# A change to a kernel

A Trainium2 kernel in raw Bass. Each change is traced through the code before it is run; then its result is given, and at the end why.

## The inputs

From the reference program:

~~~python
D_MODEL = 1024
BATCH = 1
SEQ = 512
DEPTH = 2
MIX_WIDTH = D_MODEL
MLA_HEADS = 8
MLA_NOPE_DIM = 64
MLA_ROPE_DIM = 32
MLA_V_DIM = 64
MLA_Q_LORA = 384
MLA_KV_LORA = 256
MLA_WIDTH = MLA_HEADS * MLA_V_DIM
ROPE_THETA = 10000.0
Q_BLOCK = 128
CONV_CH = MIX_WIDTH - MLA_WIDTH
CONV_GROUPS = 8
CONV_K = 31
IN_COLS = MLA_Q_LORA + MLA_KV_LORA + MLA_ROPE_DIM + 2 * CONV_CH
D_FF = 2816
FFN_CONV_K = 3
EPS = 1e-6
DEPTH_2 = 1
HEAD_DIM = 64
N_HEADS = D_MODEL // HEAD_DIM
NSA_HEADS = N_HEADS // 2
SWA_HEADS = N_HEADS - NSA_HEADS
NSA_KV = 2
NSA_GROUP = NSA_HEADS // NSA_KV
SWA_KV = 2
SWA_GROUP = SWA_HEADS // SWA_KV
MIX_WIDTH_2 = (NSA_HEADS + SWA_HEADS) * HEAD_DIM
SWA_WINDOW = 128
NSA_WINDOW = 512
CMP_LEN = 32
CMP_STRIDE = 16
CMP_HIDDEN = 256
SLC_BLOCK = 64
SLC_TOPK = 16
NSA_BRANCHES = 3
BAND_QBLOCK = 128
SLC_QCHUNK = 64
CONV_WIDTH = 3
RMS_EPS = 1e-6
NEG = -1e30
BIG = 1e9
IN_WIDTH = int(sum(IN_SIZES))
IN_SPLITS = [int(v) for v in np.cumsum(IN_SIZES)[:-1]]
def setup_inputs(seed=0):
    out = dict(first_inputs(seed))
    for name, value in second_inputs(seed + 1).items():
        if name != "x":
            out[name + "_2"] = value
    return out
def setup_inputs(seed=0):
    import zlib
    import numpy as np
    out = dict(_drawn_inputs(seed))
    spreads = {}
    factors = {'g_mix': 5.745,
     'g_q': 8.0,
     'g_kv': 8.0,
     'g_conv_ln': 4.236,
     'b_conv_ln': 3.011,
     'g_ffn': 3.615,
     'b_dw_ffn': 2.997,
     'swa_sinks_2': 5.153,
     'conv_b_2': 3.495,
     'b_dw_conv': 3.233}
    for name, (base, spread) in spreads.items():
        noise = np.random.default_rng([zlib.crc32(name.encode()), seed]).standard_normal(out[name].shape)
        drawn = base * np.exp(spread * noise) if base else spread * noise
        out[name] = __import__('jax').numpy.asarray(drawn.astype(out[name].dtype))
    for name, factor in factors.items():
        out[name] = (out[name] * factor).astype(out[name].dtype)
    return out
~~~

## The kernel

This version passes the check below. Parts that the changes do not touch are left out, as marked.

~~~python
import concourse.bass as bass
from concourse import mybir
from contextlib import ExitStack, contextmanager
import numpy as np
P = 128
D, SEQ, DEPTH = 1024, 512, 2
KD = D // P
NT = SEQ // P
EPS = 1e-6
H, NOPE, ROPE, VD = 8, 64, 32, 64
HQ = NOPE + ROPE
QL, KVL = 384, 256
KQ, KKV = QL // P, KVL // P
CCH = D - H * VD
KC = CCH // P
TAPS = 31
PAD = TAPS // 2
SCALE1 = HQ ** -0.5
FF = 2816
KF = FF // P
RAW = 4
SPL = 2
SLAB = 1024
S_IN = 0
S_UQ = S_IN + 2 * KC + KQ + KKV + 1
S_UKV = S_UQ + H // 2
S_O = S_UKV + 2
S_UP = S_O + KD
S_DN = S_UP + 2 * KF
DN_K = (6, 6, 5, 5)
SLABS = S_DN + 4 * KD
GROUPS = SLABS // RAW
assert SLABS % RAW == 0 and sum(DN_K) == KF
Q_CQ = KQ
Q_CKV = Q_CQ + KKV
Q_MEAN = Q_CKV + KC - 2
Q_VAR = Q_MEAN + KC - 1
Q_O = Q_VAR + KD - 1
Q_DN = Q_O + KD + 1
SUM_IN, SUM_CQ, SUM_CKV, SUM_MEAN, SUM_LAST, SUM_VAR, SUM_FFN = range(7)
SUM_FIN, SUM_NSA = 1, 2
IN_ORDER = [("a", 0), ("g", 0), ("a", 1), ("g", 1), ("c", 0), ("c", 1), ("c", 2), ("c", 3), ("c", 4),
            ("a", 2), ("g", 2), ("a", 3), ("g", 3), ("r", 0)]
I_CQ, I_CKV = 7, 9
O_ORDER = (6, 7, 0, 1, 2, 3, 4, 5)
C_GMIX, C_GFFN, C_GQ, C_GKV, C_BCONV, C_GLN, C_BLN, C_BFFN, C_W0 = 0, 8, 16, 19, 21, 25, 29, 33, 77
C_CONV = 128
TAPS_ALONE = 8
def tap_order():
    left = {c: 0 for c in range(KC)}
    order = [(0, k) for k in range(TAPS_ALONE)]
    left[0] = TAPS_ALONE
    for c in range(1, KC):
        while left[c - 1] < TAPS:
            order += [(c - 1, left[c - 1]), (c, left[c])]
            left[c - 1], left[c] = left[c - 1] + 1, left[c] + 1
    return order + [(KC - 1, k) for k in range(left[KC - 1], TAPS)]
TAP_ORDER = tap_order()
C_W1, C_W2 = 256, 300
C_GNX = 344
LCOLS = 384
C2 = LCOLS * DEPTH
H2, HD2, KV2 = 8, 64, 2
CL, CS, CHID = 32, 16, 256
NC = (SEQ - CL) // CS + 1
# ... lines 66 to 68 left out
ROPED = [("kc", 0, 512), ("ks", 0, 768), ("kw", 0, 1024), ("kx", 0, 1816)] + \
    [("qn", j, j * HD2) for j in range(4)] + [("qx", j, 1304 + j * HD2) for j in range(4)]
T_ORDER = [("vc", 0, 640)] + ROPED
NG = 3 * H2
VG_COLS = ((0, 896, 128), (128, 1152, 128 + NG), (256 + NG, 1944, 128))
VG, VG_K = 384 + NG, 2
JS = CL // 2
NV, NCMP = KD // VG_K, 2 * JS // 4
# ... lines 77 to 79 left out
AT2 = {slab: n for n, slab in enumerate(SEQ2)}
T_BANK = (0, 1, 0, 1, 0, 1, 2, 3, 0, 1, 0, 2, 7)
S2_O = len(SEQ2)
assert sorted(SEQ2) == sorted([("t", i) for i in range(len(T_ORDER))] + [("v", i) for i in range(NV)] + [("c", i) for i in range(NCMP)])
def ring2(n):
    return sum(kind != "c" for kind, _ in SEQ2[:n]) % SPL
def before2(n):
    same = [m for m in range(n) if (SEQ2[m][0] == "c") == (SEQ2[n][0] == "c") and (SEQ2[n][0] == "c" or ring2(m) == ring2(n))]
    return same[-1] if same else 1
def banked_before(i):
    return [j for j in range(i) if T_BANK[j] == T_BANK[i]][-1:]
# ... lines 91 to 93 left out
G2 = DEPTH * GROUPS
SC_CMP, SC_SLC, SC_WIN, SC_SWA = range(4)
PAIRS = H2 // 2
def nsa_units(c):
    return [(b, c, t) for t in range(NT) for b in (SC_SLC, SC_WIN)]
def mixed_units(lead):
    nsa, swa = nsa_units(0) + nsa_units(1), [(SC_SWA, c, t) for c in range(PAIRS) for t in range(NT)]
    pairs = [unit for both in zip(swa, nsa[lead:]) for unit in both]
    return nsa[:lead] + pairs + swa[len(nsa) - lead:]
UNITS = mixed_units(4) + nsa_units(2) + nsa_units(3)
CHUNKS = [(b, c) for b, c, t in UNITS if t == NT - 1 and b != SC_SLC]
O_BANK = {chunk: 7 if chunk[0] == SC_SWA or chunk == (SC_WIN, 3) else 6 for chunk in CHUNKS}
def chunk_of(u):
    b, c, _ = UNITS[u]
    return (SC_WIN if b == SC_SLC else b, c)
def banked_ahead(u):
    mine = chunk_of(u)
    was = [chunk_of(n) for n in range(u) if O_BANK[chunk_of(n)] == O_BANK[mine] and chunk_of(n) != mine]
    return [CHUNKS.index(was[-1]) + 1] if was else []
def sink_new(u):
    return UNITS[u][0] == SC_SWA and (u < 2 or UNITS[u - 2][:2] != UNITS[u][:2])
U_MID = 4 * NT + PAIRS * NT
def keys_of(b, t):
    return (max(0, t - 1), min(2, t + 1)) if b == SC_SWA else (0, t + 1)
def first_col(b, t):
    return P if b == SC_SWA and t == 0 else 0
HALVES = [0]
for _b, _c, _t in UNITS:
    HALVES.append(HALVES[-1] + (keys_of(_b, _t)[1] + 1) // 2)
NCP = 32
K_EYE, K_CMP, K_DIAG, K_PREV, K_ROWV, K_INVF, K_TURN, K_SIGN, K_COS, K_SIN = (
    0, 128, 256, 384, 512, 637, 638, 639, 640, 1152)
assert K_DIAG == K_CMP + NT * NCP
KCOLS = 1664
class Tally:
    def __init__(self, sem, before, per):
        self.sem, self.before, self.per = sem, before, per
    def at(self, layer, n):
        return layer * self.per + (n + self.before)
class Link:
    def __init__(self, eng, sem):
        self.eng, self.sem, self.base, self.n, self.total = eng, sem, 0, 0, 0
    def __call__(self, ins):
        self.n += 1
        self.total += 1
        ins.then_inc(self.sem, 1)
        self.eng.wait_ge(self.sem, self.base + self.n)
    @contextmanager
    def loop(self, trips, per):
        outer, before = self.base + self.n, self.total
        with self.eng.Fori(0, trips) as i:
            self.base, self.n = i * per + outer, 0
            yield i
            assert self.total - before == per, (self.total - before, per)
        self.base, self.n, self.total = outer + trips * per, 0, before + trips * per
def build(nc, A, out):
    f32, f32r, bf16, i32 = mybir.dt.float32, mybir.dt.float32r, mybir.dt.bfloat16, mybir.dt.int32
    ALU, ACT, AX = mybir.AluOpType, mybir.ActivationFunctionType, mybir.AxisListType
    ctx = ExitStack()
    with ctx:
        def sb(name, shape, dt=f32):
            return ctx.enter_context(nc.sbuf_tensor(name, shape, dt))
        def sem(name):
            return ctx.enter_context(nc.semaphore(name))
        x = sb("x", [P, KD, SEQ])
        H_HI = -(-nc.sbuf_base // 32) * 32
# ... lines 160 to 191 left out
        ARENA = 88 * 1024
        A0 = -(-nc.sbuf_base // 128) * 128
        sb("arena", [P, ARENA // 4 + 32])
        def at(name, shape, off, dt=f32):
            n = int(np.prod(shape[1:])) * 4
            assert off + n <= ARENA, (name, off + n)
            return nc.alloc_sbuf_tensor_at(name, shape, dt, offset=A0 + off)
        KB = 1024
# ... lines 200 to 234 left out
        ct_all = at("ct_all", [P, NT, PAIRS, P], 38 * KB)
# ... lines 236 to 248 left out
        vcn = at("vcn", [P, KV2 * HD2], 85 * KB + 512)
# ... lines 250 to 253 left out
        bank = [ctx.enter_context(nc.psum_tensor(f"bank{i}", [P, SEQ], f32)) for i in range(8)]
        STAT = bank[7]
        VG_B = bank[4], bank[5], bank[2], bank[3]
        C_B = CT_B = bank[4], bank[5]
        S2_B = ((bank[0], bank[1]), (bank[2], bank[3]))
        S_B, T_B, O_B = ((bank[4], bank[5]), (bank[2], bank[7])), (bank[6], bank[0]), (bank[1], bank[3])
        OUT_B = ((0, 1), (2, 3), (4, 6), (0, 1))
        OUT_T = ((1, 4), (2, 5), (3, 6), (7, 8))
        UQ_B, K_B, V_B = ((0, 1), (2, 3), (4, 5), (0, 6)), (4, 2), (0, 1, 3, 6)
        raw_ready = [sem(f"raw_ready{i}") for i in range(RAW)]
        def tally(name, before=0, per=0):
            return Tally(sem(name), before, per)
        hi_ready = tally("hi_ready", 0, SLABS)
        lo_ready = tally("lo_ready", RAW, SLABS)
        slab_used = tally("slab_used", 0, SLABS)
# ... lines 269 to 305 left out
        ST, SU = H * NT, H // 2 * NT
# ... lines 307 to 342 left out
        flat_done = tally("flat_done")
# ... lines 344 to 353 left out
        def kview(ap):
            return ap.rearrange("l (k p) n -> p (l k) n", p=P)
        d_in, d_uq, d_ukv, d_o, d_up, d_dn = (kview(A[n]) for n in ("w_in", "w_uq", "w_ukv", "w_o", "w_up", "w_down"))
        d_in2, d_out2, d_up2, d_dn2 = (kview(A[n]) for n in ("w_in_2", "w_out_2", "w_up_2", "w_down_2"))
        def rows_of(ap):
            return ap.rearrange("(r c) -> r c", c=P)
        ROWS = [[] for _ in range(DEPTH + 1)]
        def put(c, src):
            assert c % P + src.shape[0] <= P
            ROWS[c // LCOLS].append((rows[c % P:c % P + src.shape[0], c // P, :], src))
        def put_pairs(c, src):
            to = rows[c % P:c % P + PAIRS, c // P, :].rearrange("r (e n) -> r e n", e=2)
            ROWS[c // LCOLS].append((to, src.rearrange("(e r n) -> r e n", e=2, r=PAIRS)))
# ... lines 367 to 383 left out
        JOINED = (S_IN + IN_ORDER.index(("c", 0)), S_O + 5)
        def slot(n0, k, n):
            return raw[:, n0 % RAW, 0:k * n].rearrange("p (k n) -> p k n", k=k)
        def parts(n0, k, n):
            return tuple(w[:, n0 % SPL, 0:k * n].rearrange("p (k n) -> p k n", k=k) for w in (w_hi, w_lo))
        def halves2(n0):
            if SEQ2[n0][0] == "c":
                return cw_hi[:, :], cw_lo[:, :]
            return tuple(w[:, ring2(n0), :] for w in (w_hi, w_lo))
        def parts2(n0, k, n):
            return tuple(w[:, 0:k * n].rearrange("p (k n) -> p k n", k=k) for w in halves2(n0))
# ... lines 395 to 414 left out
        def _(sp):
            def load(g, n0, dst, src):
                if n0 not in JOINED or isinstance(g, int):
                    sp.wait_ge(lo_ready.sem, g * RAW + (n0 + (n0 + 1 in JOINED and not isinstance(g, int)) - RAW + 1 + lo_ready.before))
                sp.dma_start(dst, src).then_inc(raw_ready[n0 % RAW], 16)
            def load_up(g, s0, i, src, k0):
                for s in range(4):
                    load(g, s0 + s, slot(s0 + s, KD, P),
                         src[:, bass.ds(k0, KD), bass.ds(i * (2 * P) + (s // 2 * P + s % 2 * FF), P)])
            def load_down(g, s0, i, src, k0):
                for s in range(8):
                    load(g, s0 + s, slot(s0 + s, DN_K[s % 4], P),
                         src[:, bass.ds(k0 + sum(DN_K[:s % 4]), DN_K[s % 4]), bass.ds(i * (2 * P) + s // 4 * P, P)])
# ... lines 428 to 461 left out
            for p, (kind, i) in enumerate(SEQ2):
# ... lines 463 to 466 left out
                if kind == "t":
# ... lines 468 to 472 left out
                    sp.dma_start(slot(p, KD, P)[:, :, HD2:P], d_in2[:, :, c + PAIRS * HD2:c + (PAIRS + 1) * HD2])\
                        .then_inc(q2_ready[i - (len(T_ORDER) - 2 * PAIRS)], 16)
                elif kind == "v":
                    to, of = slot(p, VG_K, VG), d_in2[:, i * VG_K:(i + 1) * VG_K, :]
# ... lines 477 to 484 left out
            for n, (k0, j) in enumerate([(PAIRS, j) for j in range(4)] + [(0, m // 2) for m in O_ORDER[::2]]):
                to = slot(S2_O + n, PAIRS, 2 * P)
                of = A["w_out_2"][0].rearrange("(z e c p) n -> z e p c n", z=2, e=2, c=PAIRS)[k0 // PAIRS]
                load(G2, S2_O + n, to[0:HD2, :, :], of[0, :, :, j * 2 * P:(j + 1) * 2 * P])
                sp.dma_start(to[HD2:P, :, :], of[1, :, :, j * 2 * P:(j + 1) * 2 * P]).then_inc(o2_ready[n], 16)
            with sp.Fori(0, KF // 2) as i:
                load_up(i + G2, S2_UP, i, d_up2, 0)
# ... lines 492 to 499 left out
        def _(pe):
            mm = nc.tensor.matmul
            def mm3(o, w, m, start, stop):
                (wh, wl), (mh, ml) = w, m
                mm(o, wh, mh, start=start, stop=False)
                mm(o, wh, ml, start=False, stop=False)
                return mm(o, wl, mh, start=False, stop=stop)
            def slab_ready(g, n0):
                pe.wait_ge(lo_ready.sem, g * RAW + (n0 + 1 + lo_ready.before))
            def sum_parts(L, n, of, slot, to=None, start=True, stop=True):
                pe.wait_ge(sum_lo.sem, sum_lo.at(L, n + 1))
                to = STAT if to is None else to
                mm(to[:, :], ones_r[:, :], of[:, slot, 0, :], start=start, stop=False)
                last = mm(to[:, :], ones_r[:, :], of[:, slot, 1, :], start=False, stop=stop)
                if stop:
                    last.then_inc(stat_done.sem, 1)
            def sums(L, n_ready, n_free):
                pe.wait_ge(ssq_done.sem, ssq_done.at(L, n_ready - 1))
                if n_free is not None:
                    pe.wait_ge(rstd_done.sem, rstd_done.at(L, n_free))
                mm(STAT[:, :], ones[:, :], ssq[:, :], start=True, stop=False)
                pe.wait_ge(ssq_done.sem, ssq_done.at(L, n_ready))
                mm(STAT[:, :], ones[:, :], sq[:, :], start=False, stop=True).then_inc(stat_done.sem, 1)
            def turn_rows(b):
                pe.wait_ge(rows_ready[b], 16 * len(ROWS[b]))
                for q in range(3):
                    last = nc.tensor.transpose(bank[4 + b][:, q * P:(q + 1) * P], rows[:, 3 * b + q, :], eye)
                last.then_inc(setup_t.sem, 1)
# ... lines 528 to 540 left out
            def up_slab(g, L, i, s, s0, order, k0, between=None):
                slab_ready(g, s0 + s)
                pe.wait_ge(z_done.sem, z_done.at(L, i * 4 + (s - 3)))
                w = parts(s0 + s, KD, P)
                for n, k in enumerate(order):
                    if k0 is not None:
                        pe.wait_ge(op_lo.sem, op_lo.at(L, k0 + n + 1))
                    last = mm3(bank[s][:, :], (w[0][:, k, :], w[1][:, k, :]), (h_hi[:, k, :], h_lo[:, k, :]),
                               n == 0, n == KD - 1)
                    if between:
                        between(n)
                last.then_inc(slab_used.sem, 1)
            def up(g, L, i, s0, order):
                for s in range(4):
                    up_slab(g, L, i, s, s0, order, None)
# ... lines 556 to 570 left out
            with pe.Fori(0, DEPTH) as L:
# ... lines 572 to 623 left out
                def scores(u):
# ... lines 625 to 635 left out
                    for e in range(2):
                        mm(S_B[u % 2][e][:, :], qT[:, 2 * c + e, t * P:(t + 1) * P], kT[:, 2 * c + e, :],
                           start=True, stop=True).then_inc(s_done.sem, 1)
                scores(0)
                pe.wait_ge(qn_done.sem, qn_done.at(L, H))
# ... lines 641 to 665 left out
                def values(u):
                    c, t = divmod(u, NT)
                    if c >= 2 and t == 0:
                        pe.wait_ge(y_lo.sem, y_lo.at(L, c - 1))
                    pe.wait_ge(pt_done.sem, pt_done.at(L, 2 * (u + 1)))
                    for k in range(NT):
                        for e in range(2):
                            h = 2 * c + e
                            last = mm(O_B[c % 2][e * VD:(e + 1) * VD, t * P:(t + 1) * P], vN[:, k, h * VD:(h + 1) * VD],
                                      pt[:, u % 2, 2 * k + e, :], start=k == 0, stop=k == NT - 1)
                    last.then_inc(o_done.sem, 1)
# ... lines 677 to 683 left out
                def wo(m, z, k0, k1):
                    n0 = S_O + 4 * z + (m // 2 if z == 0 else O_ORDER.index(m) // 2)
                    w = parts(n0, KC, 2 * P)
                    for k in range(k0, k1):
                        kk = KC * z + k
                        last = mm3(bank[m][:, :], [p[:, k, m % 2 * P:(m % 2 + 1) * P] for p in w],
                                   [(uq if z else yq)[:, k, x, :] for x in range(2)], kk == 0, kk == KD - 1)
                    return last
# ... lines 692 to 695 left out
                pe.wait_ge(rstd_done.sem, rstd_done.at(L, 3))
                sum_parts(L, SUM_MEAN, s_at, 1, stop=False)
                sum_parts(L, SUM_LAST, s_at, 0, start=False)
                wo(1, 0, 1, KC - 1)
                pe.wait_ge(y_lo.sem, y_lo.at(L, KC))
# ... lines 701 to 722 left out
                def sum_ffn(n):
                    if n == 2:
                        pe.wait_ge(rstd_done.sem, rstd_done.at(L, 4))
                        sum_parts(L, SUM_FFN, s_at, 0)
# ... lines 727 to 734 left out
            N = DEPTH
# ... lines 736 to 756 left out
            def value_slab(p, i):
                w = parts2(p, VG_K, VG)
                for t in range(NT):
                    tok = slice(t * P, (t + 1) * P)
                    for kk in range(VG_K):
                        k = i * VG_K + kk
                        last = mm3(VG_B[t][:, 0:VG], (h_hi[:, k, tok], h_lo[:, k, tok]),
                                   (w[0][:, kk, :], w[1][:, kk, :]), k == 0, k == KD - 1)
                last.then_inc(slab_used.sem, 1)
            def hidden_slab(p, i):
                t, q = divmod(i, JS // 4)
                pe.wait_ge(xe_l.sem, t + 1)
                if i == 0:
                    pe.wait_ge(rcol_done.sem, 2)
                w = parts2(p, 4, CHID)
                for jj in range(4):
                    j = 4 * q + jj
                    last = mm3(bank[6 + t][:, 0:CHID], [z[:, t, j:j + 2, :].rearrange("p a c -> p (a c)") for z in (xe_hi, xe_lo)],
                               [z[:, jj, :] for z in w], j == 0, j == JS - 1)
                last.then_inc(slab_used.sem, 1)
            def root_columns():
                pe.wait_ge(rr_done.sem, 1)
                for t in range(NT):
                    last = mm(bank[6][:, t:t + 1], zr[0:1, 0, t * P:(t + 1) * P], ones[0:1, 0:1], start=True, stop=True)
                last.then_inc(rcol_mm.sem, 1)
            def cmp_turn(t):
                pe.wait_ge(hidc_done.sem, t + 1)
                for m in range(2):
                    last = nc.tensor.transpose(bank[6 + t][:, m * 2 * NCP:(m + 1) * 2 * NCP], hidc[0:2 * NCP, t, m * P:(m + 1) * P],
                                               const[0:2 * NCP, K_EYE:K_EYE + 2 * NCP])
                last.then_inc(hid_t.sem, 1)
            def cmp_keys():
                pe.wait_ge(w2_ready, 48)
                pe.wait_ge(hid_done.sem, 2)
                for m in range(2):
                    last = mm(bank[4][:, 0:2 * NCP], w2k[:, m, :], hid[:, m, :], start=m == 0, stop=m == 1)
                last.then_inc(kv_mm.sem, 1)
            def cmp_values():
                pe.wait_ge(hid_done.sem, 4)
                pe.wait_ge(sw_done.sem, 9)
                for m in range(2):
                    last = mm(bank[1][0:2 * NCP, 0:HD2], hid[:, 2 + m, :], w2v[:, m, :], start=m == 0, stop=m == 1)
                last.then_inc(kv_mm.sem, 1)
            def half(h):
                return slice(h % 2 * HD2, (h % 2 + 1) * HD2)
            def cmp_scores():
                pe.wait_ge(kv_done.sem, 2)
                pe.wait_ge(rope_done.sem, 8)
                for t in range(NT):
                    for c in range(PAIRS):
                        o = (t % 2 * PAIRS + c) * 2 * NCP
                        last = mm(C_B[t // 2][:, o:o + 2 * NCP], qn[:, c, t * P:(t + 1) * P], kcT[:, :], start=True, stop=True)
                    if t % 2 == 1:
                        last.then_inc(cs_mm.sem, 1)
            def cmp_turned(t):
                pe.wait_ge(coef_done.sem, t // 2 + 1)
                if t >= 2:
                    pe.wait_ge(ct_done.sem, t - 1)
                for c in range(PAIRS):
                    h = (t % 2 * PAIRS + c) * 2
                    last = nc.tensor.transpose(CT_B[t % 2][0:2 * NCP, c * P:(c + 1) * P],
                                               cs[:, t // 2, h:h + 2, :].rearrange("p h n -> p (h n)"), eye)
                last.then_inc(ct_mm.sem, 1)
            def turn_between(k):
                if 3 <= k < 3 + NT:
                    cmp_turned(k - 3)
            for p, (kind, i) in enumerate(SEQ2):
                slab_ready(G2, p)
                if kind == "t":
                    turned_slab(p, i, turn_between if i == len(T_ORDER) - 1 else None)
                elif kind == "v":
                    value_slab(p, i)
# ... lines 829 to 842 left out
            def scores2(u):
                b, c, t = UNITS[u]
                q, k = {SC_SLC: (qn, "ks"), SC_WIN: (qn, "kw"), SC_SWA: (qx, "kx")}[b]
                k0, n = keys_of(b, t)
                if u >= 2:
                    pe.wait_ge(e_done.sem, e_done.at(N, 2 * (u - 1)))
                if u == 0:
                    pe.wait_ge(kv_done.sem, 4)
                    pe.wait_ge(sw_done.sem, 10)
                if u == 1:
                    pe.wait_ge(sw_done.sem, 11)
                if b == SC_SWA and t == 0:
                    pe.wait_ge(rope_done.sem, len(ROPED) - PAIRS + 1 + c)
                o = S2_B[u % 2]
                c0 = first_col(b, t)
                for e in range(2):
                    mm(o[e][:, c0:c0 + n * P], q[half(e), c, t * P:(t + 1) * P],
                       k2[k][half(e), k0 * P:(k0 + n) * P], start=True, stop=False)
                for e in range(2):
                    if n == 2 and b == SC_SWA:
                        last = mm(o[e][:, 0:2 * P], eye_b[:, :], band_b[:, :], start=False, stop=True)
                    else:
                        last = mm(o[e][:, c0 + (n - 1) * P:c0 + n * P], eye_b[:, :], band_b[:, P:2 * P], start=False, stop=True)
                    if sink_new(u):
                        last = mm(o[e][:, 2 * P:2 * P + 1], eye, sinks[:, c + PAIRS * e:c + PAIRS * e + 1], start=True, stop=True)
                    last.then_inc(s_done.sem, 1)
            def turn2(u):
                b, c, t = UNITS[u]
                n = keys_of(b, t)[1]
                pe.wait_ge(r_done.sem, r_done.at(N, 2 * (u + 1)))
                for j in range(0, n, 2):
                    hv = HALVES[u] + j // 2
                    if hv >= 2:
                        pe.wait_ge(pt_done.sem, pt_done.at(N, hv - 1))
                    for k in range(j, min(j + 2, n)):
                        for e in range(2):
                            last = nc.tensor.transpose(bank[4 + hv % 2][:, (k % 2 * 2 + e) * P:(k % 2 * 2 + e + 1) * P],
                                                       pr2[:, u % 3, e, k * P:(k + 1) * P], eye)
                    last.then_inc(t_done.sem, 1)
            def values2(u):
                b, c, t = UNITS[u]
                k0, n = keys_of(b, t)
                v0 = {SC_SLC: 0, SC_WIN: 1, SC_SWA: 2}[b] * P
                o = bank[O_BANK[chunk_of(u)]]
                tok = slice(t * P, (t + 1) * P)
                if u == 0:
                    pe.wait_ge(ct_done.sem, NT)
                if t == 0 and b != SC_WIN:
                    if chunk_of(u) == (SC_SWA, 0):
                        pe.wait_ge(sw_done.sem, len(ROPED))
                    for n_ahead in banked_ahead(u):
                        pe.wait_ge(y_done.sem, y_done.at(N, n_ahead))
                    if chunk_of(u) == (SC_WIN, 3):
                        pe.wait_ge(rstd_done.sem, rstd_done.at(N, 3))
                pe.wait_ge(pt_done.sem, pt_done.at(N, HALVES[u + 1]))
                for k in range(n):
                    for e in range(2):
                        last = mm(o[half(e), tok], v2[:, k0 + k, v0 + e * HD2:v0 + (e + 1) * HD2], pt2[:, u % 2, 2 * k + e, :],
                                  start=b != SC_WIN and k == 0, stop=b == SC_SWA and k == n - 1)
                if b == SC_WIN:
                    last = mm(o[:, tok], vcn[0:2 * NCP, :], ct_all[0:2 * NCP, t, c, :], start=False, stop=True)
                last.then_inc(o_done.sem, 1)
            for s in range(len(UNITS) + 3):
                if s < len(UNITS):
                    scores2(s)
                if s >= 3:
                    values2(s - 3)
                if 2 <= s < len(UNITS) + 2:
                    turn2(s - 2)
                if s == U_MID + 5:
                    sums(N, PAIRS + 1, 2)
            def out_part(m, z, k0, k1):
                w = parts(S2_O + 4 * z + (m // 2 if z == 0 else O_ORDER.index(m) // 2), PAIRS, 2 * P)
                for k in range(k0, k1):
                    kk = k if z else PAIRS + k
                    last = mm3(bank[m][:, :], [p[:, k, m % 2 * P:(m % 2 + 1) * P] for p in w],
                               (h_hi[:, kk, :], h_lo[:, kk, :]), z == 0 and k == 0, z == 1 and k == PAIRS - 1)
                return last
            pe.wait_ge(op_lo.sem, op_lo.at(N, PAIRS))
            for m in range(KD):
                if m % 2 == 0:
                    slab_ready(G2, S2_O + m // 2)
                if m == 6:
                    pe.wait_ge(y_done.sem, y_done.at(N, 7))
                if m == 7:
                    pe.wait_ge(rstd_done.sem, rstd_done.at(N, 4))
                if m == 3:
                    out_part(m, 0, 0, 2)
                    pe.wait_ge(y_done.sem, y_done.at(N, 8))
                    pe.wait_ge(rstd_done.sem, rstd_done.at(N, 3))
                    sum_parts(N, SUM_NSA, s_nsa, 0)
                last = out_part(m, 0, 2 if m == 3 else 0, PAIRS)
                if m % 2 == 1:
                    last.then_inc(slab_used.sem, 1)
            for i, m in enumerate(O_ORDER):
                if i % 2 == 0:
                    slab_ready(G2, S2_O + 4 + i // 2)
                for k in range(PAIRS):
                    if i == 0:
                        pe.wait_ge(op_lo.sem, op_lo.at(N, PAIRS + k + 1))
                    last = out_part(m, 1, k, k + 1)
                last.then_inc(o2_even.sem if i % 2 == 0 else slab_used.sem, 1)
            n_mix = 2 * (PAIRS + 1) + KD - 1
            pe.wait_ge(ssq_done.sem, ssq_done.at(N, n_mix - 1))
            pe.wait_ge(rstd_done.sem, rstd_done.at(N, 4))
            mm(STAT[:, :], ones[:, :], ssq[:, :], start=True, stop=False)
            pe.wait_ge(ssq_done.sem, ssq_done.at(N, n_mix))
            mm(STAT[:, :], ones[:, :], sq[:, :], start=False, stop=False)
            for c in range(2):
                pe.wait_ge(mixsq_done.sem, c + 1)
                last = mm(STAT[:, :], ones[:, :], xsq[:, c, :], start=False, stop=c == 1)
            last.then_inc(stat_done.sem, 1)
            pe.wait_ge(rstd_done.sem, rstd_done.at(N, 5))
            w = [parts(S2_UP + s, KD, P) for s in range(2)]
# ... lines 957 to 959 left out
            def up_chunk(s, k):
                last = mm3(bank[s][:, :], (w[s][0][:, k, :], w[s][1][:, k, :]), (h_hi[:, k, :], h_lo[:, k, :]),
                           k == 0, k == KD - 1)
                if k == KD - 1:
                    last.then_inc(slab_used.sem, 1)
            for k in range(KD):
                pe.wait_ge(xsq_done.sem, k + 1)
                last = mm(STAT[:, :], ones[:, :], xsq[:, k % 4, :], start=k == 0, stop=k == KD - 1)
                last.then_inc(xsq_used.sem if k < KD - 1 else stat_done.sem, 1)
                pe.wait_ge(op_lo.sem, op_lo.at(N, KD + k + 1))
# ... lines 970 to 980 left out
            def turn_x(n):
                t, b = divmod(n, 2)
                if n >= 4:
                    pe.wait_ge(xt_done.sem, n - 3)
                for c in range(4):
                    last = nc.tensor.transpose(bank[n % 4][:, c * P:(c + 1) * P], x[:, 4 * b + c, t * P:(t + 1) * P], eye)
                last.then_inc(xt_t.sem, 1)
# ... lines 988 to 991 left out
            def turn_mix(t, c):
                return nc.tensor.transpose(bank[OUT_B[t][c // 4]][:, c % 4 * P:(c % 4 + 1) * P], mixg[:, c, t * P:(t + 1) * P], eye)
            pe.wait_ge(mixg_done.sem, KD - 1)
            def turn_ahead(t):
                for c in range(KD - 1):
                    last = turn_mix(t, c)
                    if c == 3:
                        last.then_inc(out_t.sem, 1)
# ... lines 1000 to 1004 left out
            for t in range(NT):
                tok = slice(t * P, (t + 1) * P)
                mm(STAT[:, t:t + 1], ssq[:, tok], ones[:, 0:1], start=True, stop=False)
                last = mm(STAT[:, t:t + 1], tz[:, 3, tok], ones[:, 0:1], start=False, stop=True)
            last.then_inc(col_stat.sem, 1)
            turn_ahead(2)
# ... lines 1011 to 1019 left out
        def _(act):
            A_ = nc.scalar.activation
# ... lines 1022 to 1025 left out
            def split(L, g, n0):
                act.wait_ge(raw_ready[n0 % RAW], (g + (n0 // RAW + 1)) * 16)
                if isinstance(g, int) and g == G2 and SPL <= n0 < S2_O:
                    kind, i = SEQ2[n0]
                    if kind == "v":
                        act.wait_ge(vg_ready[i], 16 * (len(VG_COLS) - 1))
                    if kind == "t" and T_ORDER[i][0][0] == "q":
                        act.wait_ge(q2_ready[i - (len(T_ORDER) - 2 * PAIRS)], 16)
                    act.wait_ge(slab_used.sem, G2 * RAW + before2(n0) + 1)
                    A_(halves2(n0)[0], raw[:, n0 % RAW, :], ACT.Copy).then_inc(hi_ready.sem, 1)
# ... lines 1036 to 1045 left out
            def log_exp_table():
                nc.scalar.preload_act_table_set("natural_log_exp_and_others")
            def inv_root(L, n_stat, n, width, table=False, eps=True):
                if table:
                    log_exp_table()
                act.wait_ge(stat_done.sem, stat_done.at(L, n_stat))
                link(A_(rstd[:, n % 2, :], STAT[:, :], ACT.Ln, bias=epsc[:, :] if eps else 0.0, scale=1.0 / width))
                A_(rstd[:, n % 2, :], rstd[:, n % 2, :], ACT.Exp, scale=-0.5).then_inc(rstd_done.sem, 1)
            def sum_high(to, slot, src):
                A_(to[:, slot, 0, :], src, ACT.Copy).then_inc(sum_hi.sem, 1)
            def op_high(L, n, dst, c):
                act.wait_ge(op_f.sem, op_f.at(L, n + 1))
                A_(dst, tz[:, c % 4, :], ACT.Copy).then_inc(op_hi.sem, 1)
            def gain_high(L, n_x, m, gain):
                act.wait_ge(x_done.sem, x_done.at(L, n_x))
                A_(h_hi[:, m, :], x[:, m, :], ACT.Copy, scale=gain).then_inc(op_hi.sem, 1)
            def col_rows(b, n_turn):
                act.wait_ge(setup_t.sem, n_turn)
                A_(cols[:, b * LCOLS:(b + 1) * LCOLS], bank[4 + b][:, 0:LCOLS], ACT.Copy).then_inc(cols_done.sem, 1)
# ... lines 1065 to 1087 left out
            act.wait_ge(cols_done.sem, 3)
            def up(g, L, i, s0, c_w1, c_b, fn, table=None, ahead=False):
                for j in range(2):
                    for s in (2 * j, 2 * j + 1):
# ... lines 1092 to 1145 left out
                def spread_rope(n):
                    a, b = ((1, 2), (2, 4), (4, H))[n]
                    heads = (b - a + 1) // 2
                    if n:
                        A_(kT[64:128, a:b:2, :], kT[64:128, 0:1, :].to_broadcast([64, heads, SEQ]), ACT.Copy)
                    o = a + 1 - a % 2
                    A_(kT[64:96, o:b:2, :], kT[96:128, 0:1, :].to_broadcast([32, heads, SEQ]), ACT.Copy, scale=-1.0)
                    A_(kT[96:128, o:b:2, :], kT[64:96, 0:1, :].to_broadcast([32, heads, SEQ]), ACT.Copy).then_inc(kr_spread.sem, 1)
# ... lines 1154 to 1172 left out
                def normalise(u):
                    act.wait_ge(r_done.sem, r_done.at(L, u + 1))
                    for e in range(2):
                        st = 2 * (u % 4) + e
                        A_(pr[:, u % 3, e, :], pr[:, u % 3, e, :], ACT.Copy, scale=rinv[:, st:st + 1]).then_inc(p_done.sem, 1)
                def turned(u):
                    if u >= 2:
                        act.wait_ge(o_done.sem, o_done.at(L, u - 1))
                    for j in range(2):
                        act.wait_ge(t_done.sem, t_done.at(L, 2 * u + j + 1))
                        A_(pt[:, u % 2, 4 * j:4 * j + 4, :], T_B[j][:, :].rearrange("p (k n) -> p k n", n=P),
                           ACT.Copy).then_inc(pt_done.sem, 1)
# ... lines 1185 to 1277 left out
            N = DEPTH
            def squares_ring(nx, gains):
                for c in range(KD):
                    act.wait_ge(x_done.sem, x_done.at(N, nx + c + 1))
                    if c >= 4:
                        act.wait_ge(xsq_used.sem, c - 3)
                    A_(xsq[:, c % 4, :], x[:, c, :], ACT.Square).then_inc(xsq_done.sem, 1)
                    gain_high(N, nx + c + 1, c, cols[:, gains + c:gains + c + 1])
            def step2(n0):
                split(N, G2, n0 + SPL)
                act.wait_ge(slab_used.sem, G2 * RAW + n0 + 1)
            def copied(i):
                if i >= 3:
                    act.wait_ge(rope_done.sem, i - 2)
                kind, b = T_ORDER[i][0], bank[T_BANK[i]]
                sc = HD2 ** -0.5 if kind[0] == "q" else 1.0
                dst = vc_raw[:, :] if kind == "vc" else tz[:, (i - 1) % 2, :]
                A_(dst, b[:, :], ACT.Copy, scale=sc).then_inc(rc_done.sem, 1)
                for h in range(4 * (i > 0)):
                    last = A_(swapped[(i - 1) % 2][h * 32:(h + 1) * 32, :], b[(h ^ 1) * 32:((h ^ 1) + 1) * 32, :], ACT.Copy, scale=sc)
                if i > 0:
                    last.then_inc(sw_done.sem, 1)
            def blocks_high(t):
                act.wait_ge(xe_f.sem, t + 1)
                A_(xe_hi[:, t, :, :], xe[:, t, :, :], ACT.Copy).then_inc(xe_h.sem, 1)
            def values_out(tokens):
                act.wait_ge(rcol_done.sem, 2)
                for t in tokens:
                    r = r_in[:, t:t + 1]
                    A_(v2[:, t, 0:2 * P], VG_B[t][:, 0:2 * P], ACT.Copy, scale=r).then_inc(v2_done.sem, 1)
                    A_(v2[:, t, 2 * P:3 * P], VG_B[t][:, 2 * P + NG:VG], ACT.Copy, scale=r).then_inc(v2_done.sem, 1)
            def gates_out():
                for t in range(NT):
                    A_(gates[:, t * NG:(t + 1) * NG], VG_B[t][:, 2 * P:2 * P + NG], ACT.Exp,
                       scale=r_neg[:, t:t + 1]).then_inc(gate_exp.sem, 1)
                nc.scalar.preload_act_table(ACT.Gelu_apprx_tanh)
            def hidden_out(t):
                A_(hidc[0:2 * NCP, t, :], bank[6 + t][0:2 * NCP, 0:CHID], ACT.Gelu_apprx_tanh).then_inc(hidc_done.sem, 1)
            def turned_out(t):
                act.wait_ge(hid_t.sem, t + 1)
                for m in range(2):
                    A_(hid[:, 2 * t + m, :], bank[6 + t][:, m * 2 * NCP:(m + 1) * 2 * NCP], ACT.Copy).then_inc(hid_done.sem, 1)
            for p, (kind, i) in enumerate(SEQ2):
                if p == 0:
# ... lines 1322 to 1363 left out
                if (kind, i) == ("t", 7):
                    act.wait_ge(kv_mm.sem, 1)
                    act.wait_ge(flat_done.sem, 2)
                    for e in range(2):
                        A_(kcT[e * HD2:(e + 1) * HD2, e * NCP:(e + 1) * NCP], bank[4][e * HD2:(e + 1) * HD2, e * NCP:(e + 1) * NCP],
# ... lines 1369 to 1455 left out
        def _(dve):
            v = nc.vector
            link = Link(dve, dve_link)
            def col(c):
                return lc[:, c:c + 1]
            def split(g, n0):
                dve.wait_ge(hi_ready.sem, g * RAW + (n0 + 1))
                if isinstance(g, int) and g == G2 and SPL <= n0 < S2_O:
                    hi, lo = halves2(n0)
                    v.tensor_tensor(lo, raw[:, n0 % RAW, :], hi.bitcast(f32), ALU.subtract).then_inc(lo_ready.sem, 1)
                    return
                for dst, src in split_aps(g, n0):
                    last = v.tensor_tensor(dst(w_lo), src(raw), dst(w_hi).bitcast(f32), ALU.subtract)
                last.then_inc(lo_ready.sem, 1)
# ... lines 1470 to 1482 left out
            def sum_low(L, n, to, slot, src):
                dve.wait_ge(sum_hi.sem, sum_hi.at(L, n + 1))
                v.tensor_tensor(to[:, slot, 1, :], src, to[:, slot, 0, :].bitcast(f32), ALU.subtract).then_inc(sum_lo.sem, 1)
# ... lines 1486 to 1519 left out
            def low_in(c):
                dve.wait_ge(op_hi.sem, c + 1)
                v.scalar_tensor_tensor(h_lo[:, c, :], x[:, c, :], cols[:, C_GMIX + c:C_GMIX + c + 1], h_hi[:, c, :].bitcast(f32),
                                       ALU.mult, ALU.subtract).then_inc(op_lo.sem, 1)
# ... lines 1524 to 1536 left out
            v.tensor_tensor(gn, gn, cols[:, C2_FIN:C2_FIN + KD], ALU.mult).then_inc(gfa_done.sem, 1)
            def up(g, L, i, s0, shifts, tap, n_root, ahead=False):
                for j in range(2):
                    for s in (2 * j, 2 * j + 1):
# ... lines 1541 to 1577 left out
            with link.loop(DEPTH, 2 + KC + 2 * KF) as L:
# ... lines 1579 to 1647 left out
                def inverse(u):
                    st = 2 * (u % 4)
                    dve.wait_ge(e_done.sem, e_done.at(L, 2 * (u + 1)))
                    v.reciprocal(rinv[:, st:st + 2], rsum[:, st:st + 2]).then_inc(r_done.sem, 1)
                def attend(s):
                    if s < SU:
                        for e in range(2):
                            st = 2 * (s % 4) + e
                            dve.wait_ge(s_done.sem, s_done.at(L, 2 * s + e + 1))
                            v.tensor_reduce(nmax[:, st:st + 1], S_B[s % 2][e][:, :], AX.X, ALU.max, negate=True).then_inc(nm_done.sem, 1)
                    if 4 <= s <= SU:
                        inverse(s - 1)
                    if NT + 4 <= s < SU + 4 and (s - 4) % NT == 0:
                        attended_low((s - 4) // NT - 1)
                def attended_low(c):
                    dve.wait_ge(y_hi.sem, y_hi.at(L, c + 1))
                    v.tensor_tensor(yq[:, c, 1, :], O_B[c % 2][:, :], yq[:, c, 0, :].bitcast(f32), ALU.subtract).then_inc(y_lo.sem, 1)
# ... lines 1665 to 1702 left out
                def low(i):
                    n = KQ + KKV + i
                    dve.wait_ge(op_hi.sem, op_hi.at(L, n + 1))
                    m = O_ORDER[i]
                    v.scalar_tensor_tensor(h_lo[:, m, :], x[:, m, :], col(C_GFFN + m), h_hi[:, m, :].bitcast(f32),
                                           ALU.mult, ALU.subtract).then_inc(op_lo.sem, 1)
# ... lines 1709 to 1739 left out
            N = DEPTH
# ... lines 1741 to 1754 left out
            def blocks_low(t):
                dve.wait_ge(xe_h.sem, t + 1)
                v.tensor_tensor(xe_lo[:, t, :, :], xe[:, t, :, :], xe_hi[:, t, :, :].bitcast(f32), ALU.subtract)\
                    .then_inc(xe_l.sem, 1)
# ... lines 1759 to 1787 left out
            def cmp_back():
# ... lines 1789 to 1801 left out
                for z in range(2):
                    v.tensor_tensor(cs[:, z, :, :], cs[:, z, :, :],
                                    coef[:, z, :].rearrange("p (h o) -> p h o", o=1).to_broadcast([P, NT * PAIRS, NCP]),
                                    ALU.mult).then_inc(coef_done.sem, 1)
            v.memset(kcT[:, :], 0.0).then_inc(flat_done.sem, 1)
            v.memset(vcn[:, :], 0.0).then_inc(flat_done.sem, 1)
            for p, (kind, i) in enumerate(SEQ2):
                if p == 0:
# ... lines 1810 to 1850 left out
            def evict(i):
                b, c = CHUNKS[i]
                dve.wait_ge(o_done.sem, o_done.at(N, UNITS.index((b, c, NT - 1)) + 1))
                v.tensor_copy((yw if b == SC_SWA else yn)[:, c, :], bank[O_BANK[b, c]][:, :]).then_inc(y_done.sem, 1)
            def op_first(n, src, gcol, rn, slot):
                v.scalar_tensor_tensor(tz[:, slot, :], src, cols[:, gcol:gcol + 1], rstd[:, rn, :],
                                       ALU.mult, ALU.mult).then_inc(op_f.sem, 1)
            def op_low(n, c, slot):
                dve.wait_ge(op_hi.sem, op_hi.at(N, n + 1))
                v.tensor_tensor(h_lo[:, c, :], tz[:, slot, :], h_hi[:, c, :].bitcast(f32), ALU.subtract).then_inc(op_lo.sem, 1)
            for s in range(len(UNITS) + 4):
                if s >= 4:
                    b, c, t = UNITS[s - 4]
                    if t == NT - 1 and b != SC_SLC:
                        evict(CHUNKS.index((b, c)))
                if s < len(UNITS):
                    b, c, t = UNITS[s]
                    n = keys_of(b, t)[1] * P + (b == SC_SWA)
                    for e in range(2):
                        st = 2 * (s % 4) + e
                        dve.wait_ge(s_done.sem, s_done.at(N, 2 * s + e + 1))
                        v.tensor_reduce(nmax[:, st:st + 1], S2_B[s % 2][e][:, first_col(b, t):first_col(b, t) + n], AX.X, ALU.max, negate=True).then_inc(nm_done.sem, 1)
                if s == 5:
                    rope(len(ROPED) - 1)
                if s == 8:
                    split(G2, S2_O - 1 + SPL)
                if 1 <= s <= len(UNITS):
                    u = s - 1
                    b, c, t = UNITS[u]
                    n = keys_of(b, t)[1] * P
                    st = 2 * (u % 4)
# ... lines 1882 to 1937 left out
        def _(pool):
            p = nc.gpsimd
            link = Link(pool, pool_link)
            p.memset(rows[:, :, :], 0.0).then_inc(fixed_p.sem, 1)
            def first(a, b, op):
                p.tensor_tensor(ssq[:, :], a, b, op).then_inc(ssq_done.sem, 1)
            def add(a, n):
                pool.wait_ge(ssq_done.sem, n)
                p.tensor_tensor(ssq[:, :], ssq[:, :], a, ALU.add).then_inc(ssq_done.sem, 1)
            def square(chunk, n):
                pool.wait_ge(ssq_done.sem, n)
                link(p.tensor_tensor(sq[:, :], chunk, chunk, ALU.mult))
                p.tensor_tensor(ssq[:, :], ssq[:, :], sq[:, :], ALU.add).then_inc(ssq_done.sem, 1)
            def square_last(chunk, n):
                pool.wait_ge(ssq_done.sem, n)
                p.tensor_tensor(sq[:, :], chunk, chunk, ALU.mult).then_inc(ssq_done.sem, 1)
            def zero(L, stat):
                pool.wait_ge(stat_done.sem, stat_done.at(L, stat))
                one = ones[:, 0:1].to_broadcast([P, SEQ])
                first(one, one, ALU.subtract)
            def squares(L, n0, count, chunk, ready, stat, whole):
                zero(L, stat)
                for c in range(count):
                    ready(c)
                    (square if whole or c < count - 1 else square_last)(chunk(c), ssq_done.at(L, n0 + c))
            def scaled(L, i, m):
                pool.wait_ge(xf_done.sem, xf_done.at(L, i * 2 + (m + 1)))
                pool.wait_ge(s2_done.sem, s2_done.at(L, i * 2 + m))
                p.tensor_tensor(ssq2[:, :], ssq2[:, :], zr[:, m, :], ALU.add).then_inc(s2_done.sem, 1)
            def squares_down(L, chunk, stat, n0, nx, last):
                if last:
                    one = ones[:, 0:1].to_broadcast([P, SEQ])
                    link(p.tensor_tensor(ssq2[:, :], one, one, ALU.subtract))
                zero(L, stat)
                with link.loop(KD // 2 - 1, 2) as i:
                    for m in range(2):
                        pool.wait_ge(x_done.sem, x_done.at(L, i * 2 + (nx + m + 1)))
                        square(chunk(i, m), ssq_done.at(L, i * 2 + (n0 + m)))
                        if last:
                            scaled(L, i, m)
                for c in range(KD - 2, KD - (not last)):
                    pool.wait_ge(x_done.sem, x_done.at(L, nx + c + 1))
                    square(chunk(KD // 2 - 1, c % 2), ssq_done.at(L, n0 + c))
                    if last:
                        scaled(L, KD // 2 - 1, c % 2)
            pool.wait_ge(fixed.sem, 1)
            with link.loop(DEPTH, KD + 1) as L:
                pool.wait_ge(stat_done.sem, stat_done.at(L, 1))
                pool.wait_ge(ve_done.sem, ve_done.at(L, 1))
                pool.wait_ge(csq_done.sem, csq_done.at(L, 1))
                first(csq[:, 0, :], zr[:, 1, :], ALU.add)
                for c in range(1, KQ):
                    pool.wait_ge(csq_done.sem, csq_done.at(L, c + 1))
                    add(csq[:, c, :], ssq_done.at(L, c))
                pool.wait_ge(stat_done.sem, stat_done.at(L, 2))
                pool.wait_ge(ve_done.sem, ve_done.at(L, 2))
                pool.wait_ge(csq_done.sem, csq_done.at(L, KQ + 1))
                first(csq[:, KQ, :], zr[:, 1, :], ALU.add)
                for c in range(KQ + 1, KQ + KKV):
                    pool.wait_ge(csq_done.sem, csq_done.at(L, c + 1))
                    add(csq[:, c % 4, :], ssq_done.at(L, c))
                def whole(c):
                    pool.wait_ge(tap_done.sem, tap_done.at(L, TAP_ORDER.index((c, TAPS - 1)) + 1))
                pool.wait_ge(stat_done.sem, stat_done.at(L, 3))
                whole(0)
                whole(1)
                first(cacc[:, 0, :], cacc[:, 1, :], ALU.add)
                for c in range(2, KC - 1):
                    whole(c)
                    add(cacc[:, c, :], ssq_done.at(L, Q_CKV + c - 1))
                pool.wait_ge(stat_done.sem, stat_done.at(L, 4))
                pool.wait_ge(cenq_done.sem, cenq_done.at(L, 2))
                first(tz[:, 0, :], tz[:, 1, :], ALU.add)
                for c in range(2, KC):
                    pool.wait_ge(cenq_done.sem, cenq_done.at(L, c + 1))
                    add(tz[:, c, :], ssq_done.at(L, Q_MEAN + c - 1))
                pool.wait_ge(stat_done.sem, stat_done.at(L, 5))
                pool.wait_ge(xs_done.sem, xs_done.at(L, 2))
                first(tz[:, 0, :], tz[:, 1, :], ALU.add)
                for c in range(2, KD):
                    pool.wait_ge(xs_done.sem, xs_done.at(L, c + 1))
                    add(tz[:, c % 4, :], ssq_done.at(L, Q_VAR + c - 1))
                squares_down(L, lambda i, m: x[:, bass.ds(i * 2 + m, 1), :].rearrange("p a n -> p (a n)"), 6, Q_O + 1, KD, True)
            N = DEPTH
            squares(N, 1, PAIRS, lambda c: yw[:, c, :], lambda c: pool.wait_ge(y_done.sem, y_done.at(N, CHUNKS.index((SC_SWA, c)) + 1)), 2, False)
            squares(N, PAIRS + 2, PAIRS, lambda c: yn[:, c, :],
                    lambda c: pool.wait_ge(y_done.sem, y_done.at(N, CHUNKS.index((SC_WIN, c)) + 1)), 3, True)
            n_mix = 2 * (PAIRS + 1)
            squares(N, n_mix + 1, KD - 2, lambda c: mix[:, O_ORDER[c], :], lambda c: pool.wait_ge(mix_done.sem, c + 1), 4, False)
            squares_down(N, lambda i, m: zr[:, m, :], 5, n_mix + KD, 2 * KD, False)
_INS = ["x", "positions", "g_mix", "w_in", "g_q", "w_uq", "g_kv", "w_ukv", "w_dw_conv", "b_dw_conv", "g_conv_ln",
        "b_conv_ln", "w_o", "g_ffn", "w_up", "w_dw_ffn", "b_dw_ffn", "w_down", "g_final", "w_in_2", "w_out_2",
        "attn_pre_norm_2", "attn_post_norm_2", "nsa_out_norm_2", "swa_out_norm_2", "cmp_pos_2", "cmp_w1_2",
        "cmp_w2_2", "swa_sinks_2", "ffn_pre_norm_2", "ffn_post_norm_2", "w_up_2", "conv_w_2", "conv_b_2",
        "w_down_2"]
def constants():
    k = np.zeros((P, KCOLS), np.float32)
    r = np.arange(P)
    k[:, K_EYE:K_EYE + P] = np.eye(P)
    k[:, K_DIAG:K_DIAG + P] = np.where(r[None, :] > r[:, None], -1e30, 0)
    k[:, K_PREV:K_PREV + P] = np.where(r[None, :] <= r[:, None], -1e30, 0)
    ends = np.arange(NC) * CS + CL - 1
    for t in range(NT):
        k[:, K_CMP + t * NCP:K_CMP + t * NCP + NC] = np.where(ends[None, :] <= t * P + r[:, None], 0, -1e30)
        k[:, K_CMP + t * NCP + NC:K_CMP + (t + 1) * NCP] = -1e30
    k[:, K_ROWV] = r >= CL - 1
    i = np.arange(ROPE // 2, dtype=np.float32)
    inv = (1.0 / (np.float32(10000.0) ** (i * 2 / np.float32(ROPE)))).astype(np.float32)
    k[:, K_INVF] = np.tile(inv, 8)
    k[0:32, K_TURN] = 0.25
    k[96:128, K_TURN] = 0.25
    k[:, K_SIGN] = 1
    k[48:64, K_SIGN] = -1
    k[64:80, K_SIGN] = -1
    half = HD2 // 2
    inv = (np.float32(10000.0) ** (-np.arange(half, dtype=np.float32) / np.float32(half))).astype(np.float32)
    a = np.arange(SEQ, dtype=np.float32)[None, :] * np.tile(inv, P // half)[:, None]
    k[:, K_COS:K_COS + SEQ] = np.cos(a)
    k[:, K_SIN:K_SIN + SEQ] = np.sin(a) * np.where(r % HD2 < half, -1, 1)[:, None]
    return k
def kernel(**inputs):
    import concourse.bacc as bacc
    from concourse.bass_utils import run_bass_kernel_spmd
    nc = bacc.Bacc("TRN2", target_bir_lowering=False, num_devices=1)
    arrays = {n: np.ascontiguousarray(inputs[n]) for n in _INS}
    arrays["consts"] = constants()
    aps = {n: nc.dram_tensor(f"in_{n}", a.shape, mybir.dt.from_np(a.dtype), kind="ExternalInput").ap()
           for n, a in arrays.items()}
    out = nc.dram_tensor("out", (1, SEQ, D), mybir.dt.float32, kind="ExternalOutput").ap()
    build(nc, aps, out)
    r = run_bass_kernel_spmd(nc, [{f"in_{n}": a for n, a in arrays.items()}], core_ids=[0])
    return r.results[0]["out"]
~~~

## The check

Each version is built for the chip and then run in the instruction-level simulator with its race detector on. The run must end, and the outputs must be finite and agree with the reference within bounds. A version can fail by a data race, a semaphore race, a deadlock, NaN or inf, wrong values, a read of memory that it has not written, or a refusal by the build. The simulator fills memory that was never written with NaN and refuses most reads of bytes that still belong to an earlier tile.

## Change 1, to the kernel above

~~~diff
--- before.py
+++ after.py
@@ -900,15 +900,16 @@
                         last = mm(o[half(e), tok], v2[:, k0 + k, v0 + e * HD2:v0 + (e + 1) * HD2], pt2[:, u % 2, 2 * k + e, :],
                                   start=b != SC_WIN and k == 0, stop=b == SC_SWA and k == n - 1)
                 if b == SC_WIN:
-                    last = mm(o[:, tok], vcn[0:2 * NCP, :], ct_all[0:2 * NCP, t, c, :], start=False, stop=True)
+                    for e in range(2):
+                        last = mm(o[half(e), tok], vcn[:, e * HD2:(e + 1) * HD2], ct_all[:, t, c, :], start=False, stop=True)
                 last.then_inc(o_done.sem, 1)
             for s in range(len(UNITS) + 3):
                 if s < len(UNITS):
                     scores2(s)
+                if 2 <= s < len(UNITS) + 2:
+                    turn2(s - 2)
                 if s >= 3:
                     values2(s - 3)
-                if 2 <= s < len(UNITS) + 2:
-                    turn2(s - 2)
                 if s == U_MID + 5:
                     sums(N, PAIRS + 1, 2)
             def out_part(m, z, k0, k1):
~~~

### Trace

1. Hunk one, in `values2`: for `SC_WIN`, one matmul over `vcn[0:2 * NCP, :]` and `ct_all[0:2 * NCP, t, c, :]` becomes two, one per `half(e)`, over all 128 partitions. It touches banks 6 and 7 and `o_done`. Hunk two, in the PE unit loop: `turn2(s - 2)` moves ahead of `values2(s - 3)`. It touches banks 4 and 5, `pr2`, `r_done`, `pt_done` and `t_done`.

2. Shapes. `vcn[:, e*64:(e+1)*64]` is [128, 64] and `ct_all[:, t, c, :]` is [128, 128], so the output is [64, 128]; `o[half(e), tok]` is 64 partitions by 128 columns. Both operands are f32 in SBUF starting at partition 0, and the outputs start at 0 and 64. These are legal operands.

3. Does the split preserve the sum? The old output row m is the sum over rows 0..63 of `vcn[r, m]` times `ct_all[r]`. The new half e computes the same for m in its 64 columns, plus rows 64..127. The matmul set is equal provided those extra rows add zero.

4. Who writes rows 64..127 of `vcn`? `v.memset(vcn[:, :], 0.0)` covers all 128 partitions. The value output is `bank[1][0:2 * NCP, 0:HD2]`, 64 rows, so the later fill has data only for rows 0..63. The extra stationary rows are zero, and the fill was already ordered before u = 0, because `scores2(0)` waits `kv_done` at 4.

5. Who writes rows 64..127 of `ct_all`? `cmp_turned` writes `CT_B[t % 2][0:2 * NCP, ...]`, and the copy into `ct_all` is in left-out lines. If that copy covers 64 rows, the remainder holds what the arena had at 38 to 46 KiB (4*4*128*4 = 8192 bytes). Zero times any finite value is zero; zero times NaN is NaN. The danger is therefore confined to bytes never written, or an earlier non-finite pattern. `ct_all` is an overlay made by `alloc_sbuf_tensor_at` on an 88 KiB arena shared across phases, but the tenants' offsets are not printed. No printed line shows these rows to be unwritten, and none proves them written. This stays an open exposure.

6. Accumulation bits. For an SLC unit, k = 0 uses `start=True` for each half, and the following WIN unit uses start False. The Trainium skill's PSUM page says a first matmul clears a bank by the quadrants written; half 0 covers quadrants 0 and 1, half 1 covers 2 and 3. The new matmuls write those same quadrants and columns with `start=False`, so bits are set and they add. `last` is the e = 1 matmul, and the tensor engine page states matmuls complete in program order, so one `o_done` increment still covers both.

7. Can the new order deadlock? At PE step s, `turn2(u)` with u = s-2 waits `r_done` at 2(u+1) and `pt_done` at hv-1. First trip s = 2: u = 0, unit (SLC,0,0), hv = 0, so there is no `pt_done` wait and no `values2`. At s = 3: u = 1, hv = 1, again none; then `values2(0)`.

8. Middle trip, a unit with n = 4: hv = HALVES[u] and HALVES[u]+1, so the larger wait is `pt_done` at HALVES[u], all copies of unit u-1 = s-3. With `pt2` two deep, that copy needs values of unit s-5, issued at PE step s-2. That precedes the moved call. It does not need `values2(s-3)`.

9. Does `r_done` for u = s-2 need `values2(s-3)`? The DVE evicts `UNITS[s - 4]` first in its step, then reduces unit s, then handles unit s-1. Unit s-2 is thus handled at DVE step s-1, whose eviction covers unit s-5, issued at PE step s-2. Even the eviction at DVE step s needs only unit s-4, from PE step s-1. Parts of the ACT and DVE loops are left out and are not guessed at.

10. Last trips: with U units, s = U+1 runs `turn2(U-1)` then `values2(U-2)`; s = U+2 runs only `values2(U-1)`. All units are covered once. Banks 4 and 5 remain guarded by `pt_done`, and `pr2` is three deep with an earlier read, so its reuse guard is unaffected.

11. Weighing: the order change closes on the wait arithmetic, and the arithmetic change closes on the full `vcn` memset. The riskiest new access is the upper half of `ct_all`; `v.memset(vcn[:, :], 0.0)` neutralises finite residue, leaving NaN from unwritten arena bytes as the residual risk. The forecast is a pass, with moderate confidence.

Verdict before the run: it passes the check (chance of passing: 57 in 100).

### Result

The version read memory that it had not written, or went out of bounds.

~~~text
RuntimeError: Attempt to read data for sbuf tensor ct_all_87 (id: 77) accessed memory that's potentially conflicting with
  - xe_hi_91 (line 198, 
~~~

## Trying a fix

Step 5 found this fault. The refused tensor `ct_all_87` (id 77) is the operand widened to `ct_all[:, t, c, :]`, and `xe_hi_91` overlaps it; the message is cut after "line 198". The repair tried here limits both contraction operands to the `2 * NCP` rows, keeping the split.

~~~diff
--- before.py
+++ after.py
@@ -902,5 +902,5 @@
                 if b == SC_WIN:
                     for e in range(2):
-                        last = mm(o[half(e), tok], vcn[:, e * HD2:(e + 1) * HD2], ct_all[:, t, c, :], start=False, stop=True)
+                        last = mm(o[half(e), tok], vcn[0:2 * NCP, e * HD2:(e + 1) * HD2], ct_all[0:2 * NCP, t, c, :], start=False, stop=True)
                 last.then_inc(o_done.sem, 1)
             for s in range(len(UNITS) + 3):
~~~

Both matmuls now read the 64 rows that the passing kernel read, so the overlap with `xe_hi` is out of reach and the sum is unchanged. `o_done` still rises once per unit. The remaining risk is the moved `turn2`: left-out ACT lines could lean on `t_done` covering `values2` of the unit before. A two-deep `pt2` only needs `values2` of two units before, which still precedes it, so a pass is likely. Chance of passing: 86 in 100.

The patched version passed the check.

The run confirms that slicing both operands to `0:2 * NCP` cures the refused read; the patched version was not run on a chip. It gives up the contraction over 128 partitions. The two matmuls per `half(e)` and the earlier `turn2` stay. "Step 5 found this fault" claims too much: step 5 left the rows open and weighed only unwritten or non-finite bytes.

## Why change 1 failed

The check "refuses most reads of bytes that still belong to an earlier tile", and that rule decides the case. It goes by the bytes that an operand spans, not by what they contribute to the sum. `ct_all` is placed in `arena` at 38 KB, and the printed transposes feeding it fill only `CT_B[t % 2][0:2 * NCP, ...]`. So no printed line writes rows 64 to 127 under the name `ct_all`, and those bytes remained with the earlier tile, which the message names as `xe_hi_91`; the printed `blocks_high` fills `xe_hi` on all 128 partitions.

Before the change the slice `ct_all[0:2 * NCP, t, c, :]` kept the matmul off them, and `ct_done` at `NT` ordered the rows it did read.

On a chip the harm is likely none (not run): the added rows meet rows of `vcn` zeroed by `v.memset(vcn[:, :], 0.0)`, so finite residue adds zero, and only residue that is not finite would harm the sum.

The trace in hindsight. Step 5 reached the place and asked who writes the rows, but went wrong in judging it: "The danger is therefore confined to bytes never written, or an earlier non-finite pattern." It treated the question as one of arithmetic, while the refusal does not depend on the bytes' value. Step 11 repeated this when it let the zeros in `vcn` count as closing all but "NaN from unwritten arena bytes".

The printed code pointed the other way: the old slice stopped at `2 * NCP`, and step 5 itself noted that the arena is shared across phases. With no printed writer for the upper rows, the stated rule made a refused read the likely result.

The deciding steps for the new order, 8 and 9, hold against the printed lines, and the patched version passed with `turn2` still ahead of `values2`.

To carry over. When an operand slice is widened over a tile overlaid on shared memory, find the writer of the added partitions under that tile's own name; a zero in the other operand protects the sum from finite residue, not the read check.
